# A change to a kernel

A Trainium2 kernel in Tile for eight cores. Each change is traced through the code before it is run; then its result is given, and at the end why.

## The reference

~~~python
import math
import jax, jax.numpy as jnp
from jax import lax
import numpy as np
D_MODEL = 1024
BATCH = 1
SEQ = 512
DEPTH = 2
HEAD_DIM = 64
N_HEADS_DSWA = 8
DSWA_GROUPS = ((128, 1), (512, 4), (2048, 16))
N_HEADS_DIFF = 4
DIFF_VDIM = 2 * HEAD_DIM
WIDTH_DSWA = N_HEADS_DSWA * HEAD_DIM
WIDTH_DIFF = N_HEADS_DIFF * DIFF_VDIM
MIX_WIDTH = WIDTH_DSWA + WIDTH_DIFF
IN_SPLITS = (WIDTH_DSWA,) * 4 + (WIDTH_DIFF,) * 4
IN_COLS = sum(IN_SPLITS)
ROPE_THETA = 500000.0
ROPE_DIM = HEAD_DIM // 4
PLE_DIM = 256
Q_BLOCK = 128
RMS_EPS = 1e-6
SUBLN_EPS = 1e-5
kernel_name = "hymba_dswa_diffattn_ple"
def rmsnorm(x, g, eps=RMS_EPS):
    xf = x.astype(jnp.float32)
    y = xf * lax.rsqrt(jnp.mean(xf * xf, axis=-1, keepdims=True) + eps)
    return (y * g.astype(jnp.float32)).astype(x.dtype)
def rope_partial(x, pos):
    half = ROPE_DIM // 2
    inv = jnp.power(ROPE_THETA, -jnp.arange(half, dtype=jnp.float32) * (2.0 / ROPE_DIM))
    ang = pos.astype(jnp.float32)[:, None] * inv[None, :]
    cos, sin = jnp.cos(ang), jnp.sin(ang)
    xr = x[..., :ROPE_DIM].astype(jnp.float32)
    x1, x2 = xr[..., :half], xr[..., half:]
    rot = jnp.concatenate([x1 * cos - x2 * sin, x2 * cos + x1 * sin], axis=-1).astype(x.dtype)
    return jnp.concatenate([rot, x[..., ROPE_DIM:]], axis=-1)
def dilated_window_group(q, k, v, window, dilation):
    b, h, s, dh = q.shape
    w = window // dilation
    unit = w * dilation
    sp = -(-s // unit) * unit
    L = sp // dilation
    nb = L // w
    def to_blocks(t):
        t = jnp.pad(t, ((0, 0), (0, 0), (0, sp - s), (0, 0)))
        t = t.reshape(b, h, L, dilation, dh).swapaxes(2, 3)
        return t.reshape(b, h, dilation, nb, w, dh)
    def with_prev(t):
        prev = jnp.pad(t[:, :, :, :-1], ((0, 0), (0, 0), (0, 0), (1, 0), (0, 0), (0, 0)))
        return jnp.concatenate([prev, t], axis=4)
    qb = to_blocks(q)
    kc = with_prev(to_blocks(k))
    vc = with_prev(to_blocks(v))
    sc = jnp.einsum('bhrnqd,bhrnkd->bhrnqk', qb, kc).astype(jnp.float32) * (dh ** -0.5)
    i = jnp.arange(w)[:, None]
    j = jnp.arange(2 * w)[None, :]
    dist = w + i - j
    band = (dist >= 0) & (dist <= w)
    mask = band[None] & ((jnp.arange(nb)[:, None, None] > 0) | (j >= w)[None])
    sc = jnp.where(mask, sc, -jnp.inf)
    m = jnp.max(sc, axis=-1, keepdims=True)
    e = jnp.exp(sc - m)
    den = jnp.sum(e, axis=-1)
    o = jnp.einsum('bhrnqk,bhrnkd->bhrnqd', e, vc.astype(jnp.float32)) / den[..., None]
    lse = m[..., 0] + jnp.log(den)
    def from_blocks(t):
        rest = t.shape[5:]
        t = t.reshape((b, h, dilation, L) + rest).swapaxes(2, 3)
        return t.reshape((b, h, sp) + rest)[:, :, :s]
    return from_blocks(o), from_blocks(lse)
def dilated_attention(q, k, v):
    outs, lses = [], []
    for window, dilation in DSWA_GROUPS:
        o, lse = dilated_window_group(q, k, v, window, dilation)
        outs.append(o)
        lses.append(lse)
    wts = jax.nn.softmax(jnp.stack(lses, axis=0), axis=0)
    return jnp.sum(wts[..., None] * jnp.stack(outs, axis=0), axis=0).astype(q.dtype)
def diff_attention(q, k, v, lam, lambda_init, subln_gain):
    b, h, _, s, dh = q.shape
    nq = s // Q_BLOCK
    qb = q.reshape(b, h, 2, nq, Q_BLOCK, dh).transpose(3, 0, 1, 2, 4, 5)
    kpos = jnp.arange(s)
    def block(args):
        qblk, idx = args
        qpos = idx * Q_BLOCK + jnp.arange(Q_BLOCK)
        sc = jnp.einsum('bhcqd,bhckd->bhcqk', qblk, k).astype(jnp.float32) * (dh ** -0.5)
        causal = kpos[None, :] <= qpos[:, None]
        pr = jax.nn.softmax(jnp.where(causal, sc, -jnp.inf), axis=-1)
        a = pr[:, :, 0] - lam * pr[:, :, 1]
        return jnp.einsum('bhqk,bhkd->bhqd', a.astype(v.dtype), v)
    o = lax.map(block, (qb, jnp.arange(nq)))
    o = o.transpose(1, 2, 0, 3, 4).reshape(b, h, s, DIFF_VDIM)
    return rmsnorm(o, subln_gain, SUBLN_EPS) * (1.0 - lambda_init)
def hybrid_layer(h, p_i, layer_idx, norm_gain, w_in, w_out, lq1, lk1, lq2, lk2,
                 subln_gain, ple_norm_gain, w_ple_gate, w_ple):
    b, s, _ = h.shape
    pos = jnp.arange(s)
    u = rmsnorm(h, norm_gain) @ w_in
    qa, ka, va, ga, qd, kd, vd, gd = jnp.split(u, list(np.cumsum(IN_SPLITS)[:-1]), axis=-1)
    def heads_a(t):
        return t.reshape(b, s, N_HEADS_DSWA, HEAD_DIM).transpose(0, 2, 1, 3)
    qa_h = rope_partial(heads_a(qa), pos)
    ka_h = rope_partial(heads_a(ka), pos)
    oa = dilated_attention(qa_h, ka_h, heads_a(va))
    oa = oa.transpose(0, 2, 1, 3).reshape(b, s, WIDTH_DSWA)
    def heads_b(t):
        return t.reshape(b, s, N_HEADS_DIFF, 2, HEAD_DIM).transpose(0, 2, 3, 1, 4)
    qd_h = rope_partial(heads_b(qd), pos)
    kd_h = rope_partial(heads_b(kd), pos)
    vd_h = vd.reshape(b, s, N_HEADS_DIFF, DIFF_VDIM).transpose(0, 2, 1, 3)
    lambda_init = 0.8 - 0.6 * math.exp(-0.3 * layer_idx)
    lam = (jnp.exp(jnp.sum(lq1.astype(jnp.float32) * lk1.astype(jnp.float32)))
           - jnp.exp(jnp.sum(lq2.astype(jnp.float32) * lk2.astype(jnp.float32)))
           + lambda_init)
    od = diff_attention(qd_h, kd_h, vd_h, lam, lambda_init, subln_gain)
    od = od.transpose(0, 2, 1, 3).reshape(b, s, WIDTH_DIFF)
    y = jnp.concatenate([oa * jax.nn.silu(ga), od * jax.nn.silu(gd)], axis=-1) @ w_out
    h = h + y
    gate = jax.nn.sigmoid(rmsnorm(h, ple_norm_gain) @ w_ple_gate)
    return h + (p_i @ w_ple) * gate
def setup_float32(seed: int = 0) -> dict:
    key = jax.random.key(0)
    ks = jax.random.split(key, 16)
    f32 = jnp.float32
    nrm = lambda k, shape, scale: jax.random.normal(k, shape, f32) * scale
    return {
        "x": nrm(ks[0], (BATCH, SEQ, D_MODEL), 1.0),
        "p": nrm(ks[1], (DEPTH, BATCH, SEQ, PLE_DIM), 1.0),
        "attn_norm_gain": 1.0 + nrm(ks[2], (DEPTH, D_MODEL), 0.02),
        "w_in": nrm(ks[3], (DEPTH, D_MODEL, IN_COLS), D_MODEL ** -0.5),
        "w_out": nrm(ks[4], (DEPTH, MIX_WIDTH, D_MODEL), MIX_WIDTH ** -0.5),
        "lambda_q1": nrm(ks[5], (DEPTH, HEAD_DIM), 0.1),
        "lambda_k1": nrm(ks[6], (DEPTH, HEAD_DIM), 0.1),
        "lambda_q2": nrm(ks[7], (DEPTH, HEAD_DIM), 0.1),
        "lambda_k2": nrm(ks[8], (DEPTH, HEAD_DIM), 0.1),
        "subln_gain": 1.0 + nrm(ks[9], (DEPTH, DIFF_VDIM), 0.02),
        "ple_norm_gain": 1.0 + nrm(ks[10], (DEPTH, D_MODEL), 0.02),
        "w_ple_gate": nrm(ks[11], (DEPTH, D_MODEL, D_MODEL), D_MODEL ** -0.5),
        "w_ple": nrm(ks[12], (DEPTH, PLE_DIM, D_MODEL), 0.5 * PLE_DIM ** -0.5),
        "final_norm_gain": 1.0 + nrm(ks[13], (D_MODEL,), 0.02),
    }
def reference_float32(x, p, attn_norm_gain, w_in, w_out, lambda_q1, lambda_k1, lambda_q2,
              lambda_k2, subln_gain, ple_norm_gain, w_ple_gate, w_ple, final_norm_gain):
    h = x
    for i in range(DEPTH):
        h = hybrid_layer(h, p[i], i, attn_norm_gain[i], w_in[i], w_out[i],
                         lambda_q1[i], lambda_k1[i], lambda_q2[i], lambda_k2[i],
                         subln_gain[i], ple_norm_gain[i], w_ple_gate[i], w_ple[i])
    return rmsnorm(h, final_norm_gain)
_drawn_inputs = setup_float32
def setup_float32(seed=0):
    import zlib
    import numpy as np
    out = dict(_drawn_inputs(seed))
    spreads = {}
    factors = {'attn_norm_gain': 3.275,
     'subln_gain': 6.817,
     'ple_norm_gain': 8.0,
     'final_norm_gain': 2.745}
    for name, (base, spread) in spreads.items():
        noise = np.random.default_rng([zlib.crc32(name.encode()), seed]).standard_normal(out[name].shape)
        drawn = base * np.exp(spread * noise) if base else spread * noise
        out[name] = __import__('jax').numpy.asarray(drawn.astype(out[name].dtype))
    for name, factor in factors.items():
        out[name] = (out[name] * factor).astype(out[name].dtype)
    return out
def setup_inputs():
    return {k: jnp.asarray(v).astype(jnp.bfloat16) for k, v in setup_float32(0).items()}
def reference(**inputs):
    out = reference_float32(**{k: v.astype(jnp.float32) for k, v in inputs.items()})
    return jax.tree.map(lambda v: v.astype(jnp.bfloat16), out)
~~~

## The kernel

This version passes the check below. Lines that stand in the diff are not repeated here, as marked.

~~~python
import math
import ml_dtypes
import numpy as np
import concourse.bass as bass
from concourse import mybir
BF = mybir.dt.bfloat16
HF = mybir.dt.float16
F32 = mybir.dt.float32
ACT = mybir.ActivationFunctionType
OP = mybir.AluOpType
AX = mybir.AxisListType
GROUPS = [list(range(8))]
S, D, L = 512, 1024, 2
NBF = ml_dtypes.bfloat16
def input_shard_spec():
    ax = ("core_a", "core_b", "hbm")
    return {"x": (None, ax, None), "p": (None, None, ax, None)}
def _log_scale():
    best = None
    for m in range(128, 256):
        a = np.float64(m) / 128.0
        b2, b3 = (np.float64(NBF(np.log(c) / a)) for c in (2.0, 3.0))
        err = max(abs(a * b2 - np.log(2.0)), abs(a * b3 - np.log(3.0)))
        if best is None or err < best[0]:
            best = (err, a, b2, b3)
    return best[1:]
def _constants():
    q = np.arange(128)[:, None]
    dist = 384 + q - np.arange(512)[None, :]
    count = (
        ((dist >= 0) & (dist <= 128)).astype(int)
        + ((dist >= 0) & (dist % 4 == 0))
        + ((dist >= 0) & (dist % 16 == 0))
    )
    alpha, b2, b3 = _log_scale()
    mask_a = np.select([count == 1, count == 2, count == 3], [0.0, b2, b3], -1e30)
    tri = np.where(np.arange(128)[None, :] <= q, 0.0, -1e30)
    eye = np.eye(128)
    rot = np.zeros((128, 128))
    inv = 500000.0 ** (-np.arange(8) * (2.0 / 16))
    ang = np.arange(S)[None, :] * inv[:, None]
    cos, sin = np.ones((128, S)), np.zeros((128, S))
    for b in (0, 64):
        for i in range(8):
            rot[b + i + 8, b + i] = -1.0
            rot[b + i, b + i + 8] = 1.0
        for o in (0, 8):
            cos[b + o : b + o + 8] = np.cos(ang)
            sin[b + o : b + o + 8] = np.sin(ang)
    cols = [eye, eye * alpha, rot, tri, mask_a]
    return np.concatenate(cols, axis=1).astype(NBF), np.concatenate([cos, sin], axis=1).astype(np.float16)
def kernel(tc, ins, outs):
    nc = tc.nc
    out = outs[0]
    c_bf, c_hf = _constants()
    const_d = nc.inline_tensor(c_bf, name="consts")
    trig_d = nc.inline_tensor(c_hf, name="trig")
    par = np.zeros((8, 128, 2), np.float32)
    for c in range(8):
        par[c, :, c % 2] = 1.0
    par_d = nc.inline_tensor(par, name="parity")
    with (
# ... lines 63 to 86 stand in the diff
        )
        nc.scalar.dma_start(
            out=gains[16:32, :], in_=ins["ple_norm_gain"].rearrange("l (k p) -> (l k) p", p=128)
        )
        nc.scalar.dma_start(
            out=gains[32:40, :], in_=ins["final_norm_gain"].rearrange("(k p) -> k p", p=128)
# ... lines 93 to 128 stand in the diff
        nc.vector.memset(ones_v[:], 1.0 / 128)
# ... lines 130 to 296 stand in the diff
                nc.scalar.activation(rv[:].rearrange("p h t -> p (h t)"), lnv[:], ACT.Exp, scale=-0.5)
                gg = sb.tile([128, 4, 64], F32, name="gg", tag="gg")
# ... lines 299 to 331 stand in the diff
~~~

## The check

Each version is built for the chip and then run in the instruction-level simulator with its race detector on. The run must end, and the outputs must be finite and agree with the reference within bounds. A version can fail by a data race, a semaphore race, a deadlock, NaN or inf, wrong values, a read of memory that it has not written, or a refusal by the build. The simulator fills memory that was never written with NaN and refuses most reads of bytes that still belong to an earlier tile. Tile gives a tile its slot at its first write; tiles of one tag take their slots in the order in which the code first writes them, while other ready work may be reordered; a deadlock over slots is found when the kernel is built.

## Change 1, to the kernel above

~~~diff
--- before.py
+++ after.py
@@ -63,24 +63,22 @@
         tc.sbuf_pool(name="w", bufs=1) as wp,
         tc.sbuf_pool(name="sb", bufs=1) as sb,
         tc.sbuf_pool(name="sm", bufs=4) as sm,
-        tc.psum_pool(name="acc", bufs=1) as pacc,
-        tc.psum_pool(name="ps", bufs=4) as pps,
+        tc.psum_pool(name="o", bufs=1) as po_,
+        tc.psum_pool(name="s", bufs=3) as ps_,
+        tc.psum_pool(name="t", bufs=3) as pt_,
     ):
         pid = nc.partition_id()
         odd = pid % 2
+        def ps(shape, dt=F32, name="s"):
+            return ps_.tile(shape, dt, name=name, tag="s")
+        def pt(shape, dt=F32, name="t"):
+            return pt_.tile(shape, dt, name=name, tag="t")
         xo = wp.tile([64, D], BF, name="xo")
         nc.sync.dma_start(out=xo[:], in_=ins["x"][0])
         cst = wp.tile([128, 1024], BF, name="cst")
         nc.scalar.dma_start(out=cst[:], in_=const_d[:, :])
-        trig = wp.tile([128, 1024], HF, name="trig")
-        nc.scalar.dma_start(out=trig[:], in_=trig_d[:, :])
         eye, aeye, rot, tri = (cst[:, 128 * i : 128 * i + 128] for i in range(4))
         mask_a = cst[:, 512:1024]
-        cos, sin = trig[:, 0:512], trig[:, 512:1024]
-        parity = wp.tile([128, 2], F32, name="parity")
-        nc.sync.dma_start(
-            out=parity[:], in_=par_d[bass.ds(pid, 1)].rearrange("a p c -> (a p) c")
-        )
         gains = wp.tile([42, 128], BF, name="gains")
         nc.scalar.dma_start(
             out=gains[0:16, :], in_=ins["attn_norm_gain"].rearrange("l (k p) -> (l k) p", p=128)
@@ -93,36 +91,49 @@
         )
         nc.scalar.dma_start(out=gains[40:42, 0:64], in_=ins["subln_gain"][:, 64:128])
         nc.scalar.dma_start(out=gains[40:42, 64:128], in_=ins["subln_gain"][:, 0:64])
-        wq, wv, wg, wo, wpg, wpl = [], [], [], [], [], []
-        for l in range(L):
-            w64 = ins["w_in"][l].rearrange("(k p) (g c) -> p k g c", p=128, c=64)
-            q_ = wp.tile([128, 8, 4, 64], BF, name=f"wq{l}")
+        wq = [wp.tile([128, 8, 4, 64], BF, name=f"wq{l}") for l in range(L)]
+        wv = [wp.tile([128, 8, 192], BF, name=f"wv{l}") for l in range(L)]
+        wg = [wp.tile([128, 8, 128], BF, name=f"wg{l}") for l in range(L)]
+        wo = [wp.tile([128, 8, D], BF, name=f"wo{l}") for l in range(L)]
+        wpg = [wp.tile([128, 8, D], BF, name=f"wpg{l}") for l in range(L)]
+        wpl = [wp.tile([128, 2, D], BF, name=f"wpl{l}") for l in range(L)]
+        w64 = [ins["w_in"][l].rearrange("(k p) (g c) -> p k g c", p=128, c=64) for l in range(L)]
+        def gate(ap):
+            nc.gpsimd.memset(ap, 0.0)
+        def head_cols(l, g):
+            return w64[l][:, :, bass.ds(g, 1), :].rearrange("p k g c -> p k (g c)")
+        def load_q(l):
             for i, seg in enumerate((0, 4, 1, 5)):
-                nc.sync.dma_start(out=q_[:, :, i, :], in_=w64[:, :, bass.ds(8 * seg + pid, 1), :].rearrange("p k g c -> p k (g c)"))
-            v_ = wp.tile([128, 8, 192], BF, name=f"wv{l}")
+                nc.sync.dma_start(out=wq[l][:, :, i, :], in_=head_cols(l, 8 * seg + pid))
+        def load_vg(l):
             for i, g in enumerate((16 + pid, 49 + pid - odd, 48 + pid - odd)):
-                nc.sync.dma_start(out=v_[:, :, 64 * i : 64 * i + 64], in_=w64[:, :, bass.ds(g, 1), :].rearrange("p k g c -> p k (g c)"))
-            g_ = wp.tile([128, 8, 128], BF, name=f"wg{l}")
+                nc.sync.dma_start(out=wv[l][:, :, 64 * i : 64 * i + 64], in_=head_cols(l, g))
             for i, g in enumerate((24 + pid + 32 * odd, 56 + pid - 32 * odd)):
-                nc.sync.dma_start(out=g_[:, :, 64 * i : 64 * i + 64], in_=w64[:, :, bass.ds(g, 1), :].rearrange("p k g c -> p k (g c)"))
-            o_ = wp.tile([128, 8, D], BF, name=f"wo{l}")
+                nc.sync.dma_start(out=wg[l][:, :, 64 * i : 64 * i + 64], in_=head_cols(l, g))
+        def load_out(l):
+            nc.sync.dma_start(out=wpl[l][:], in_=ins["w_ple"][l].rearrange("(k p) c -> p k c", p=128))
             src = ins["w_out"][l].rearrange("(k p) c -> p k c", p=128)
-            nc.sync.dma_start(out=o_[:, 0:4, :], in_=src[:, 0:4, :])
-            nc.sync.dma_start(out=o_[0:64, 4:8, :], in_=src[64:128, 4:8, :])
-            nc.sync.dma_start(out=o_[64:128, 4:8, :], in_=src[0:64, 4:8, :])
-            pg_ = wp.tile([128, 8, D], BF, name=f"wpg{l}")
+            for k in range(4):
+                nc.sync.dma_start(out=wo[l][:, k, :], in_=src[:, k, :])
+            for k in range(4, 8, 2):
+                nc.sync.dma_start(out=wo[l][0:64, k : k + 2, :], in_=src[64:128, k : k + 2, :])
+                nc.sync.dma_start(out=wo[l][64:128, k : k + 2, :], in_=src[0:64, k : k + 2, :])
             src = ins["w_ple_gate"][l].rearrange("(k p) c -> p k c", p=128)
-            nc.sync.dma_start(out=pg_[:, 0:4, :], in_=src[:, 0:4, :])
-            nc.sync.dma_start(out=pg_[:, 4:8, :], in_=src[:, 4:8, :])
-            pl_ = wp.tile([128, 2, D], BF, name=f"wpl{l}")
-            nc.sync.dma_start(out=pl_[:], in_=ins["w_ple"][l].rearrange("(k p) c -> p k c", p=128))
-            for lst, t in zip((wq, wv, wg, wo, wpg, wpl), (q_, v_, g_, o_, pg_, pl_)):
-                lst.append(t)
+            for k in range(8):
+                nc.sync.dma_start(out=wpg[l][:, k, :], in_=src[:, k, :])
+        load_q(0)
+        trig = wp.tile([128, 1024], HF, name="trig")
+        nc.scalar.dma_start(out=trig[:], in_=trig_d[:, :])
+        cos, sin = trig[:, 0:512], trig[:, 512:1024]
+        parity = wp.tile([128, 2], F32, name="parity")
+        nc.sync.dma_start(
+            out=parity[:], in_=par_d[bass.ds(pid, 1)].rearrange("a p c -> (a p) c")
+        )
         po = wp.tile([64, L, 256], BF, name="po")
-        nc.scalar.dma_start(out=po[:], in_=ins["p"].rearrange("l b s d -> s (l b) d"))
+        nc.sync.dma_start(out=po[:], in_=ins["p"].rearrange("l b s d -> s (l b) d"))
         lamv = wp.tile([128, 4, L, 64], BF, name="lamv")
         for i, n in enumerate(("lambda_q1", "lambda_k1", "lambda_q2", "lambda_k2")):
-            nc.scalar.dma_start(out=lamv[:, i], in_=ins[n][:, :].unsqueeze(0).to_broadcast([128, L, 64]))
+            nc.sync.dma_start(out=lamv[:, i], in_=ins[n][:, :].unsqueeze(0).to_broadcast([128, L, 64]))
         ones_d = wp.tile([128, 128], BF, name="ones_d")
         nc.vector.memset(ones_d[:], 1.0 / D)
         ones_v = wp.tile([128, 128], BF, name="ones_v")
@@ -130,167 +141,240 @@
         eps = wp.tile([128, 2], F32, name="eps")
         nc.vector.memset(eps[:, 0:1], 1e-6)
         nc.vector.memset(eps[:, 1:2], 1e-5)
-        gt_ps = pps.tile([128, 42], BF, name="gt_ps", tag="ps")
+        zero = wp.tile([128, 512], BF, name="zero")
+        nc.vector.memset(zero[:], 0.0)
+        nc.scalar.preload_act_table_set("natural_log_exp_and_others")
+        xt_ps = ps([128, 8, 64], BF)
+        for k in range(8):
+            nc.tensor.transpose(xt_ps[:, k, :], xo[:, 128 * k : 128 * k + 128], eye[0:64, 0:64])
+        h = wp.tile([128, 8, 64], F32, name="h0")
+        nc.vector.tensor_copy(out=h[:], in_=xt_ps[:])
+        gt_ps = pt([128, 42], BF)
         nc.tensor.transpose(gt_ps[:], gains[:], eye[0:42, 0:42])
         gt = wp.tile([128, 42], F32, name="gt")
         nc.vector.tensor_copy(out=gt[:], in_=gt_ps[:])
-        prod = wp.tile([128, 2, L, 64], F32, name="prod")
-        nc.vector.tensor_tensor(out=prod[:], in0=lamv[:, 0::2], in1=lamv[:, 1::2], op=OP.mult)
-        lsum = wp.tile([128, 2, L], F32, name="lsum")
-        nc.vector.tensor_reduce(out=lsum[:], in_=prod[:], axis=AX.X, op=OP.add)
-        lexp = wp.tile([128, 2, L], F32, name="lexp")
-        nc.scalar.activation(lexp[:], lsum[:], ACT.Exp)
-        nlam = wp.tile([128, L], F32, name="nlam")
-        nc.vector.tensor_tensor(out=nlam[:], in0=lexp[:, 1], in1=lexp[:, 0], op=OP.subtract)
-        sgain = wp.tile([128, L], F32, name="sgain")
-        for l in range(L):
-            li = 0.8 - 0.6 * math.exp(-0.3 * l)
-            nc.vector.tensor_scalar_add(nlam[:, l : l + 1], nlam[:, l : l + 1], -li)
-            nc.vector.tensor_scalar_mul(sgain[:, l : l + 1], gt[:, 40 + l : 41 + l], 1.0 - li)
-        pt_ps = pps.tile([128, L, 2, 64], BF, name="pt_ps", tag="ps")
-        for l in range(L):
-            for k in range(2):
-                nc.tensor.transpose(pt_ps[:, l, k, :], po[:, l, 128 * k : 128 * k + 128], eye[0:64, 0:64])
-        pt = wp.tile([128, L, 2, 64], BF, name="pt")
-        nc.vector.tensor_copy(out=pt[:], in_=pt_ps[:])
-        xt_ps = pps.tile([128, 8, 64], BF, name="xt_ps", tag="ps")
-        for k in range(8):
-            nc.tensor.transpose(xt_ps[:, k, :], xo[:, 128 * k : 128 * k + 128], eye[0:64, 0:64])
-        h = wp.tile([128, 8, 64], F32, name="h0")
-        nc.scalar.copy(h[:], xt_ps[:])
-        hn_all = [wp.tile([128, 8, 8, 64], HF, name=f"hn_all{l}") for l in range(L)]
+        hn_all = [wp.tile([128, 2, 8, 4, 64], HF, name=f"hn_all{l}") for l in range(L)]
         mix_in = [wp.tile([128, 8, 2, 64], HF, name=f"mix_in{l}") for l in range(L)]
         fin_all = wp.tile([64, 8, D], BF, name="fin_all")
-        def rstd(src, n):
-            sq = sb.tile([128, 8, 64], BF, name="sq", tag="sq")
-            nc.scalar.activation(sq[:], src[:], ACT.Square)
-            ms = pps.tile([128, 64], F32, name="ms", tag="ps")
-            for k in range(8):
+        def bc4(ap):
+            return ap.unsqueeze(1).to_broadcast([128, 4, 64])
+        def col4(col):
+            return gt[:, col : col + 4].unsqueeze(2).to_broadcast([128, 4, 64])
+        def squares(sq, src, hh):
+            nc.scalar.activation(sq[:, 4 * hh : 4 * hh + 4], src[:, 4 * hh : 4 * hh + 4], ACT.Square)
+        def mean_sq(ms, sq, hh):
+            for k in range(4 * hh, 4 * hh + 4):
                 nc.tensor.matmul(ms[:], lhsT=ones_d[:], rhs=sq[:, k, :], start=k == 0, stop=k == 7)
+        def rsqrt(ms):
             ln = sm.tile([128, 64], F32, name="ln", tag="ln")
             nc.scalar.activation(ln[:], ms[:], ACT.Ln, bias=eps[:, 0:1])
             r = sm.tile([128, 64], F32, name="r", tag="r")
             nc.scalar.activation(r[:], ln[:], ACT.Exp, scale=-0.5)
             return r
-        def bc8(ap):
-            return ap.unsqueeze(1).to_broadcast([128, 8, 64])
-        def gained(src, col):
+        def normed(src, col, dt=HF):
+            sq = sb.tile([128, 8, 64], BF, name="sq", tag="sq")
             hg = sb.tile([128, 8, 64], F32, name="hg", tag="hg")
-            nc.vector.tensor_tensor(out=hg[:], in0=src[:], in1=gt[:, col : col + 8].unsqueeze(2).to_broadcast([128, 8, 64]), op=OP.mult)
-            return hg
-        def normed(src, col, name, dt=HF):
-            r = rstd(src, name)
-            hg = gained(src, col)
             hn = sb.tile([128, 8, 64], dt, name="hn", tag="hn")
-            nc.vector.tensor_tensor(out=hn[:], in0=hg[:], in1=bc8(r[:]), op=OP.mult)
-            return hn
+            ms = pt([128, 64])
+            for hh in range(2):
+                squares(sq, src, hh)
+                mean_sq(ms, sq, hh)
+            for hh in range(2):
+                ks = slice(4 * hh, 4 * hh + 4)
+                nc.vector.tensor_tensor(out=hg[:, ks], in0=src[:, ks], in1=col4(col + 4 * hh), op=OP.mult)
+            r = rsqrt(ms)
+            for hh in range(2):
+                ks = slice(4 * hh, 4 * hh + 4)
+                nc.vector.tensor_tensor(out=hn[:, ks], in0=hg[:, ks], in1=bc4(r[:]), op=OP.mult)
+                yield hn[:, ks]
         with tc.collective(
             replica_groups=GROUPS,
             shared_outs=[t[:] for t in (*hn_all, *mix_in, fin_all)],
-            sems=5,
+            sems=8,
         ) as cc:
             for l in range(L):
-                hn = normed(h, 8 * l, f"a{l}")
                 A = hn_all[l]
-                cc.remote_dma_broadcast_einops(
-                    A[:].rearrange("p r k t -> p r (k t)"), hn[:].rearrange("p k t -> p (k t)"),
-                    remote_sem=cc.sems[2 * l], repeat="R p f -> S p R f",
-                )
-                cc.wait_inc(cc.sems[2 * l], 16, acquire=[A[:]])
-                e_ps = pps.tile([128, 8, 64], F32, name="e_ps", tag="ps")
-                for m in range(8):
-                    for k in range(2):
-                        nc.tensor.matmul(e_ps[:, m, :], lhsT=wpl[l][:, k, 128 * m : 128 * m + 128], rhs=pt[:, l, k, :], start=k == 0, stop=k == 1)
-                e = sb.tile([128, 8, 64], F32, name="e", tag="e")
-                nc.scalar.mul(e[:], e_ps[:], 0.5)
-                rots = []
-                for j, sc in ((0, 0.125), (2, 1.0)):
-                    ps = pacc.tile([128, 512], F32, name=f"qk{j}", tag=f"p{j}")
-                    for k in range(8):
-                        nc.tensor.matmul(ps[:], lhsT=wq[l][:, k, j : j + 2, :], rhs=A[:, :, k, :], start=k == 0, stop=k == 7)
+                for hh, part in enumerate(normed(h, 8 * l)):
+                    cc.remote_dma_broadcast_einops(
+                        A[:, hh].rearrange("p r k t -> p r (k t)"), part.rearrange("p k t -> p (k t)"),
+                        remote_sem=cc.sems[3 * l + hh], repeat="R p f -> S p R f",
+                    )
+                nc.scalar.preload_act_table_set("exp_and_others")
+                if l == 0:
+                    gate(wv[0][:, 0, 0:1])
+                    load_vg(0)
+                else:
+                    gate(wpl[l][:, 0, 0:1])
+                load_out(l)
+                if l == 0:
+                    prod = wp.tile([128, 2, L, 64], F32, name="prod")
+                    nc.vector.tensor_tensor(out=prod[:], in0=lamv[:, 0::2], in1=lamv[:, 1::2], op=OP.mult)
+                    lsum = wp.tile([128, 2, L], F32, name="lsum")
+                    nc.vector.tensor_reduce(out=lsum[:], in_=prod[:], axis=AX.X, op=OP.add)
+                    lexp = wp.tile([128, 2, L], F32, name="lexp")
+                    nc.scalar.activation(lexp[:], lsum[:], ACT.Exp)
+                    nlam = wp.tile([128, L], F32, name="nlam")
+                    nc.vector.tensor_tensor(out=nlam[:], in0=lexp[:, 1], in1=lexp[:, 0], op=OP.subtract)
+                    sgain = wp.tile([128, L], F32, name="sgain")
+                    for i in range(L):
+                        li = 0.8 - 0.6 * math.exp(-0.3 * i)
+                        nc.vector.tensor_scalar_add(nlam[:, i : i + 1], nlam[:, i : i + 1], -li)
+                        nc.vector.tensor_scalar_mul(sgain[:, i : i + 1], gt[:, 40 + i : 41 + i], 1.0 - li)
+                    pt_ps = ps([128, L, 2, 64], BF)
+                    for i in range(L):
+                        for k in range(2):
+                            nc.tensor.transpose(pt_ps[:, i, k, :], po[:, i, 128 * k : 128 * k + 128], eye[0:64, 0:64])
+                    ptok = wp.tile([128, L, 2, 64], BF, name="ptok")
+                    nc.vector.tensor_copy(out=ptok[:], in_=pt_ps[:])
+                h_hi = sb.tile([128, 8, 64], BF, name="h_hi", tag="h_hi")
+                nc.vector.tensor_copy(out=h_hi[:], in_=h[:])
+                h_lo = sb.tile([128, 8, 64], BF, name="h_lo", tag="h_lo")
+                nc.vector.tensor_tensor(out=h_lo[:], in0=h[:], in1=h_hi[:], op=OP.subtract)
+                at = sb.tile([128, 8, 8, 64], HF, name="at", tag="at")
+                qk = [ps([128, 512]) for _ in range(2)]
+                for hh in range(2):
+                    cc.wait_inc(cc.sems[3 * l + hh], 16, acquire=[A[:, hh]])
+                    nc.vector.tensor_copy(out=at[:, 4 * hh : 4 * hh + 4], in_=A[:, hh].rearrange("p r k t -> p k r t"))
+                    for j in range(2):
+                        for k in range(4):
+                            kk = 4 * hh + k
+                            nc.tensor.matmul(qk[j][:], lhsT=wq[l][:, kk, 2 * j : 2 * j + 2, :], rhs=A[:, hh, :, k, :], start=kk == 0, stop=kk == 7)
+                vps = po_.tile([128, 4, 256], F32, name="vps", tag="o")
+                def v_proj(bs):
+                    for b in bs:
+                        for k in range(8):
+                            nc.tensor.matmul(vps[:, b, 0:192], lhsT=at[:, k, 2 * b : 2 * b + 2, :], rhs=wv[l][:, k, :], start=k == 0, stop=k == 7)
+                rots, raws = [], []
+                for j, sc in ((0, 0.125), (1, 1.0)):
                     raw = sb.tile([128, 512], HF, name="raw", tag=f"raw{j}")
-                    nc.scalar.mul(raw[:], ps[:], sc)
-                    rps = pps.tile([128, 512], F32, name="rps", tag="ps")
+                    nc.scalar.mul(raw[:], qk[j][:], sc)
+                    raws.append(raw)
+                for j in range(2):
+                    raw = raws[j]
+                    rps = ps([128, 512])
                     nc.tensor.matmul(rps[:], lhsT=rot, rhs=raw[:], start=True, stop=True)
+                    u = sb.tile([128, 512], HF, name="ropeu", tag="ropeu", bufs=2)
+                    nc.vector.tensor_tensor(out=u[:], in0=raw[:], in1=cos, op=OP.mult)
                     t = sb.tile([128, 512], HF, name="ropet", tag="ropet", bufs=2)
                     nc.vector.tensor_tensor(out=t[:], in0=rps[:], in1=sin, op=OP.mult)
-                    u = sb.tile([128, 512], HF, name="ropeu", tag="ropeu", bufs=2)
-                    nc.vector.tensor_tensor(out=u[:], in0=raw[:], in1=cos, op=OP.mult)
                     rr = sb.tile([128, 512], HF, name="roped", tag=f"roped{j}")
                     nc.vector.tensor_tensor(out=rr[:], in0=u[:], in1=t[:], op=OP.add)
                     rots.append(rr)
+                    v_proj((2 * j, 2 * j + 1))
                 qt, kt = rots
-                vps = pacc.tile([128, 4, 256], F32, name="vps", tag="pv")
-                at = sb.tile([128, 8, 8, 64], HF, name="at", tag="at", bufs=1)
-                for k in range(0, 8, 4):
-                    nc.vector.tensor_copy(out=at[:, k : k + 4], in_=A[:, :, k : k + 4, :].rearrange("p r k t -> p k r t"))
-                for b in range(4):
-                    for k in range(8):
-                        nc.tensor.matmul(vps[:, b, 0:192], lhsT=at[:, k, 2 * b : 2 * b + 2, :], rhs=wv[l][:, k, :], start=k == 0, stop=k == 7)
+                vd = sb.tile([128, 4, 128], HF, name="vd", tag="vd")
+                nc.scalar.copy(vd[:], vps[:, :, 64:192])
+                seq = [(i, u_) for i in (3, 2, 1, 0) for u_ in (1, 0)]
+                sps, nms, prs, dens, tpss, ptrs = {}, {}, {}, {}, {}, {}
+                def scores(j):
+                    i, u_ = seq[j]
+                    n = 128 * (i + 1)
+                    rows = slice(64 * u_, 64 * u_ + 64)
+                    s_ = sps[j] = ps([128, 512])
+                    nc.tensor.matmul(s_[:, 0:n], lhsT=qt[rows, 128 * i : n], rhs=kt[rows, 0:n], start=True, stop=u_ == 1)
+                    if u_ == 0:
+                        nc.tensor.matmul(s_[:, 0:n], lhsT=aeye, rhs=mask_a[:, 512 - n : 512], start=False, stop=True)
+                    else:
+                        nc.tensor.matmul(s_[:, n - 128 : n], lhsT=eye, rhs=tri, start=False, stop=True, skip_group_check=True)
+                def softmax(j):
+                    i, u_ = seq[j]
+                    n = 128 * (i + 1)
+                    nm = sm.tile([128, 1], F32, name="nm", tag="nm")
+                    nc.vector.tensor_reduce(out=nm[:], in_=sps[j][:, 0:n], axis=AX.X, op=OP.max, negate=True)
+                    pr = prs[j] = sb.tile([128, 512], HF, name="pr", tag="pr", bufs=4)
+                    den = dens[j] = sm.tile([128, 1], F32, name="den", tag="den")
+                    nc.scalar.activation(pr[:, 0:n], sps[j][:, 0:n], ACT.Exp, bias=nm[:], accum_out=den[:])
+                def transposed(j):
+                    i, u_ = seq[j]
+                    rd = sm.tile([128, 1], F32, name="rd", tag="rd")
+                    nc.vector.reciprocal(rd[:], dens[j][:])
+                    dg = sm.tile([128, 128], HF, name="dg", tag="dg")
+                    nc.vector.tensor_scalar_mul(dg[:], eye, rd[:])
+                    tp = tpss[j] = pt([128, 4, 128])
+                    for b in range(i + 1):
+                        nc.tensor.matmul(tp[:, b, :], lhsT=prs[j][:, 128 * b : 128 * b + 128], rhs=dg[:], start=True, stop=True)
+                def evac(j):
+                    i, u_ = seq[j]
+                    pr_t = ptrs[j] = sb.tile([128, 4, 128], HF, name="ptr", tag="ptr", bufs=4)
+                    if j in (0, 3, 5, 6):
+                        nc.scalar.copy(pr_t[:, 0 : i + 1], tpss[j][:, 0 : i + 1])
+                    else:
+                        nc.vector.tensor_copy(out=pr_t[:, 0 : i + 1], in_=tpss[j][:, 0 : i + 1])
+                send = sb.tile([128, 8, 2, 64], HF, name="send", tag="send")
+                def values(j):
+                    i, u_ = seq[j]
+                    v_ = vd if u_ else va
+                    for b in range(i + 1):
+                        nc.tensor.matmul(ops_[:, u_, 128 * i : 128 * i + 128], lhsT=v_[:, b, :], rhs=ptrs[j][:, b, :], start=b == 0, stop=b == i)
+                    if i % 2 == 0:
+                        o_v = ops_[:, u_, 128 * i : 128 * i + 256].rearrange("p (r t) -> p r t", r=4)
+                        gr = slice(2 * i, 2 * i + 4)
+                        if u_ == 0:
+                            nc.vector.scalar_tensor_tensor(out=send[:, gr, 1, :], in0=o_v, scalar=0.5, in1=sg[:].rearrange("p (r t) -> p r t", r=8)[:, gr], op0=OP.mult, op1=OP.mult)
+                        else:
+                            nc.scalar.copy(send[:, gr, 0, :], o_v)
+                for j in range(3):
+                    scores(j)
+                softmax(0)
+                softmax(1)
                 va = sb.tile([128, 4, 128], HF, name="va", tag="va")
                 for j in range(2):
                     nc.vector.tensor_scalar(out=va[:, :, 64 * j : 64 * j + 64], in0=vps[:, :, 0:64], scalar1=parity[:, j : j + 1], scalar2=parity[:, 1 - j : 2 - j], op0=OP.mult, op1=OP.add)
-                vd = sb.tile([128, 4, 128], HF, name="vd", tag="vd")
-                nc.scalar.copy(vd[:], vps[:, :, 64:192])
-                gps = pacc.tile([128, 512], F32, name="gps", tag="p0")
+                gps = pt([128, 512])
                 for k in range(8):
-                    nc.tensor.matmul(gps[:], lhsT=wg[l][:, k, :], rhs=A[:, :, k, :], start=k == 0, stop=k == 7)
-                th = sb.tile([128, 512], F32, name="th", tag="th")
-                nc.scalar.activation(th[:], gps[:], ACT.Tanh, scale=0.5)
-                sg = sb.tile([128, 512], F32, name="sg", tag="sg")
-                nc.vector.scalar_tensor_tensor(out=sg[:], in0=th[:], scalar=1.0, in1=gps[:], op0=OP.add, op1=OP.mult)
-                send = sb.tile([128, 8, 2, 64], HF, name="send", tag="send")
-                for u_ in range(2):
-                    rows = slice(64 * u_, 64 * u_ + 64)
-                    v_ = va if u_ == 0 else vd
-                    ops_ = pacc.tile([128, 512], F32, name="ops", tag="p2")
-                    for i in range(4):
-                        n = 128 * (i + 1)
-                        sps = pps.tile([128, 512], F32, name="sps", tag="ps")
-                        nc.tensor.matmul(sps[:, 0:n], lhsT=qt[rows, 128 * i : n], rhs=kt[rows, 0:n], start=True, stop=u_ == 1)
-                        if u_ == 0:
-                            nc.tensor.matmul(sps[:, 0:n], lhsT=aeye, rhs=mask_a[:, 512 - n : 512], start=False, stop=True)
-                        else:
-                            nc.tensor.matmul(sps[:, n - 128 : n], lhsT=eye, rhs=tri, start=False, stop=True, skip_group_check=True)
-                        nm = sm.tile([128, 1], F32, name="nm", tag="nm")
-                        nc.vector.tensor_reduce(out=nm[:], in_=sps[:, 0:n], axis=AX.X, op=OP.max, negate=True)
-                        pr = sb.tile([128, 512], HF, name="pr", tag="pr", bufs=3)
-                        den = sm.tile([128, 1], F32, name="den", tag="den")
-                        nc.scalar.activation(pr[:, 0:n], sps[:, 0:n], ACT.Exp, bias=nm[:], accum_out=den[:])
-                        rd = sm.tile([128, 1], F32, name="rd", tag="rd")
-                        nc.vector.reciprocal(rd[:], den[:])
-                        dg = sm.tile([128, 128], HF, name="dg", tag="dg")
-                        nc.vector.tensor_scalar_mul(dg[:], eye, rd[:])
-                        tps = pps.tile([128, 4, 128], F32, name="tps", tag="ps")
-                        for j in range(i + 1):
-                            nc.tensor.matmul(tps[:, j, :], lhsT=pr[:, 128 * j : 128 * j + 128], rhs=dg[:], start=True, stop=True)
-                        ptr = sb.tile([128, 4, 128], HF, name="ptr", tag="ptr", bufs=3)
-                        if i % 2:
-                            nc.scalar.copy(ptr[:, 0 : i + 1], tps[:, 0 : i + 1])
-                        else:
-                            nc.vector.tensor_copy(out=ptr[:, 0 : i + 1], in_=tps[:, 0 : i + 1])
-                        for j in range(i + 1):
-                            nc.tensor.matmul(ops_[:, 128 * i : n], lhsT=v_[:, j, :], rhs=ptr[:, j, :], start=j == 0, stop=j == i)
-                    o_v = ops_[:].rearrange("p (r t) -> p r t", r=8)
-                    if u_ == 0:
-                        nc.vector.scalar_tensor_tensor(out=send[:, :, 1, :], in0=o_v, scalar=0.5, in1=sg[:].rearrange("p (r t) -> p r t", r=8), op0=OP.mult, op1=OP.mult)
-                    else:
-                        nc.scalar.copy(send[:, :, 0, :], o_v)
+                    nc.tensor.matmul(gps[:], lhsT=wg[l][:, k, :], rhs=A[:, k // 4, :, k % 4, :], start=k == 0, stop=k == 7)
+                ops_ = po_.tile([128, 2, 512], F32, name="ops", tag="o")
+                for j in range(8):
+                    transposed(j)
+                    if j + 3 < 8:
+                        scores(j + 3)
+                    if j + 2 < 8:
+                        softmax(j + 2)
+                    if j == 0:
+                        th = sb.tile([128, 512], F32, name="th", tag="th")
+                        nc.scalar.activation(th[:], gps[:], ACT.Tanh, scale=0.5)
+                        sg = sb.tile([128, 512], F32, name="sg", tag="sg")
+                    evac(j)
+                    if j == 1:
+                        nc.vector.scalar_tensor_tensor(out=sg[:], in0=th[:], scalar=1.0, in1=gps[:], op0=OP.add, op1=OP.mult)
+                    if j:
+                        values(j - 1)
+                values(7)
                 M = mix_in[l]
                 cc.remote_dma_broadcast_einops(
                     M[:].rearrange("p r a t -> p r (a t)"), send[:].rearrange("p r a t -> p r (a t)"),
-                    remote_sem=cc.sems[2 * l + 1], rearrange="R p S f -> S p R f",
+                    remote_sem=cc.sems[3 * l + 2], rearrange="R p S f -> S p R f",
                 )
-                cc.wait_inc(cc.sems[2 * l + 1], 16, acquire=[M[:]])
+                nc.scalar.preload_act_table_set("natural_log_exp_and_others")
+                if l + 1 < L:
+                    gate(wq[l + 1][:, 0, 0, 0:1])
+                    load_q(l + 1)
+                    load_vg(l + 1)
+                e_ps = ps([128, 8, 64])
+                for m in range(8):
+                    for k in range(2):
+                        nc.tensor.matmul(e_ps[:, m, :], lhsT=wpl[l][:, k, 128 * m : 128 * m + 128], rhs=ptok[:, l, k, :], start=k == 0, stop=k == 1)
+                e = sb.tile([128, 8, 64], F32, name="e", tag="e")
+                nc.vector.tensor_scalar_mul(e[:], e_ps[:], 0.5)
+                cc.wait_inc(cc.sems[3 * l + 2], 16, acquire=[M[:]])
+                od = sb.tile([128, 4, 64], F32, name="od", tag="od")
+                nc.vector.scalar_tensor_tensor(out=od[:], in0=M[:, 1::2, 0, :], scalar=nlam[:, l : l + 1], in1=M[:, 0::2, 0, :], op0=OP.mult, op1=OP.add)
                 mix = sb.tile([128, 8, 64], HF, name="mix", tag="mix")
                 nc.gpsimd.tensor_copy(out=mix[0:64, 0:4, :], in_=M[0:64, 0::2, 1, :])
-                nc.gpsimd.tensor_copy(out=mix[64:128, 0:4, :], in_=M[64:128, 1::2, 1, :])
-                od = sb.tile([128, 4, 64], F32, name="od", tag="od")
-                nc.vector.scalar_tensor_tensor(out=od[:], in0=M[:, 1::2, 0, :], scalar=nlam[:, l : l + 1], in1=M[:, 0::2, 0, :], op0=OP.mult, op1=OP.add)
+                nc.vector.tensor_copy(out=mix[64:128, 0:4, :], in_=M[64:128, 1::2, 1, :])
                 osq = sb.tile([128, 4, 64], BF, name="osq", tag="osq")
                 nc.scalar.activation(osq[:], od[:], ACT.Square)
-                vs = pps.tile([128, 256], F32, name="vs", tag="ps")
+                yps = ps([128, 8, 64])
+                for i, part in enumerate((h_hi, h_lo)):
+                    nc.tensor.matmul(yps[:].rearrange("p k t -> p (k t)"), lhsT=eye, rhs=part[:].rearrange("p k t -> p (k t)"), start=i == 0, stop=i == 1)
+                def out_proj(ks, ms_):
+                    for m in ms_:
+                        for k in ks:
+                            nc.tensor.matmul(yps[:, m, :], lhsT=wo[l][:, k, 128 * m : 128 * m + 128], rhs=mix[:, k, :], start=False, stop=k % 4 == 3, skip_group_check=True)
+                out_proj(range(4), range(4))
+                vs = pt([128, 256])
                 nc.tensor.matmul(vs[:], lhsT=ones_v[:], rhs=osq[:].rearrange("p h t -> p (h t)"), start=True, stop=True)
+                out_proj(range(4), range(4, 8))
                 lnv = sb.tile([128, 256], F32, name="lnv", tag="lnv")
                 nc.scalar.activation(lnv[:], vs[:], ACT.Ln, bias=eps[:, 1:2])
                 rv = sb.tile([128, 4, 64], F32, name="rv", tag="rv")
@@ -299,33 +383,50 @@
                 nc.vector.scalar_tensor_tensor(out=gg[0:64], in0=od[0:64], scalar=sgain[0:64, l : l + 1], in1=M[0:64, 1::2, 1, :], op0=OP.mult, op1=OP.mult)
                 nc.vector.scalar_tensor_tensor(out=gg[64:128], in0=od[64:128], scalar=sgain[64:128, l : l + 1], in1=M[64:128, 0::2, 1, :], op0=OP.mult, op1=OP.mult)
                 nc.vector.tensor_tensor(out=mix[:, 4:8, :], in0=gg[:], in1=rv[:], op=OP.mult)
-                yps = pps.tile([128, 8, 64], F32, name="yps", tag="ps")
-                for m in range(8):
-                    for k in range(8):
-                        nc.tensor.matmul(yps[:, m, :], lhsT=wo[l][:, k, 128 * m : 128 * m + 128], rhs=mix[:, k, :], start=k == 0, stop=k == 7)
+                out_proj(range(4, 8), range(8))
                 h1 = sb.tile([128, 8, 64], F32, name="h1", tag="h1")
-                nc.vector.tensor_tensor(out=h1[:], in0=yps[:], in1=h[:], op=OP.add)
                 hg = sb.tile([128, 8, 64], BF, name="hgb", tag="hgb")
-                nc.vector.tensor_tensor(out=hg[:], in0=h1[:], in1=gt[:, 16 + 8 * l : 24 + 8 * l].unsqueeze(2).to_broadcast([128, 8, 64]), op=OP.mult)
-                r = rstd(h1, f"p{l}")
-                zps = pps.tile([128, 8, 64], F32, name="zps", tag="ps")
-                for m in range(8):
-                    for k in range(8):
-                        nc.tensor.matmul(zps[:, m, :], lhsT=wpg[l][:, k, 128 * m : 128 * m + 128], rhs=hg[:, k, :], start=k == 0, stop=k == 7)
+                sq = sb.tile([128, 8, 64], BF, name="sq", tag="sq")
+                ms = pt([128, 64])
+                zps = ps([128, 8, 64])
+                nc.tensor.matmul(zps[:].rearrange("p k t -> p (k t)"), lhsT=eye, rhs=zero[:], start=True, stop=True)
+                for hh in range(2):
+                    ks = slice(4 * hh, 4 * hh + 4)
+                    nc.vector.tensor_tensor(out=hg[:, ks], in0=yps[:, ks], in1=col4(16 + 8 * l + 4 * hh), op=OP.mult)
+                    squares(sq, yps, hh)
+                    for m in range(8):
+                        for k in range(4 * hh, 4 * hh + 4):
+                            nc.tensor.matmul(zps[:, m, :], lhsT=wpg[l][:, k, 128 * m : 128 * m + 128], rhs=hg[:, k, :], start=False, stop=k % 4 == 3, skip_group_check=True)
+                        if m % 4 == 3 and hh == 1:
+                            if m == 3:
+                                mean_sq(ms, sq, 0)
+                                mean_sq(ms, sq, 1)
+                nc.vector.tensor_copy(out=h1[:], in_=yps[:])
+                r = rsqrt(ms)
+                nc.scalar.preload_act_table_set("exp_and_others")
+                h2 = sb.tile([128, 8, 64], F32, name="h2", tag="h2", bufs=2)
                 z = sb.tile([128, 8, 64], F32, name="z", tag="z")
-                nc.vector.tensor_tensor(out=z[:], in0=zps[:], in1=bc8(r[:]), op=OP.mult)
                 tz = sb.tile([128, 8, 64], F32, name="tz", tag="tz")
-                nc.scalar.activation(tz[:], z[:], ACT.Tanh, scale=0.5)
-                f = sb.tile([128, 512], F32, name="f", tag="f")
-                nc.vector.scalar_tensor_tensor(out=f[:], in0=tz[:].rearrange("p k t -> p (k t)"), scalar=1.0, in1=e[:].rearrange("p k t -> p (k t)"), op0=OP.add, op1=OP.mult)
-                h = sb.tile([128, 8, 64], F32, name="h2", tag="h2", bufs=2)
-                nc.vector.tensor_tensor(out=h[:].rearrange("p k t -> p (k t)"), in0=h1[:].rearrange("p k t -> p (k t)"), in1=f[:], op=OP.add)
-            hn = normed(h, 32, "f", BF)
-            fps = pps.tile([64, D], BF, name="fps", tag="ps")
-            for k in range(8):
-                nc.tensor.transpose(fps[:, 128 * k : 128 * k + 128], hn[:, k, :], eye)
+                f = sb.tile([128, 8, 64], F32, name="f", tag="f")
+                for hh in range(2):
+                    ks = slice(4 * hh, 4 * hh + 4)
+                    nc.vector.tensor_tensor(out=z[:, ks], in0=zps[:, ks], in1=bc4(r[:]), op=OP.mult)
+                    nc.scalar.activation(tz[:, ks], z[:, ks], ACT.Tanh, scale=0.5)
+                nc.scalar.preload_act_table_set("natural_log_exp_and_others")
+                for hh in range(2):
+                    ks = slice(4 * hh, 4 * hh + 4)
+                    nc.vector.scalar_tensor_tensor(out=f[:, ks], in0=tz[:, ks], scalar=1.0, in1=e[:, ks], op0=OP.add, op1=OP.mult)
+                    nc.vector.tensor_tensor(out=h2[:, ks], in0=h1[:, ks], in1=f[:, ks], op=OP.add)
+                h = h2
             fo = wp.tile([64, D], BF, name="fo")
-            nc.vector.tensor_copy(out=fo[:], in_=fps[:])
-            cc.remote_dma_broadcast_einops(fin_all[:], fo[:], remote_sem=cc.sems[4], repeat="R p f -> S p R f")
-            cc.wait_inc(cc.sems[4], 16, acquire=[fin_all[:]])
-        nc.sync.dma_start(out=out[0].rearrange("(r p) d -> p r d", p=64), in_=fin_all[:])
+            for hh, part in enumerate(normed(h, 32, BF)):
+                fps = ps([64, 512], BF)
+                for k in range(4):
+                    nc.tensor.transpose(fps[:, 128 * k : 128 * k + 128], part[:, k, :], eye)
+                cols = slice(512 * hh, 512 * hh + 512)
+                (nc.scalar.copy if hh else nc.vector.tensor_copy)(fo[:, cols], fps[:])
+                cc.remote_dma_broadcast_einops(fin_all[:, :, cols], fo[:, cols], remote_sem=cc.sems[6 + hh], repeat="R p f -> S p R f")
+            for hh in range(2):
+                cols = slice(512 * hh, 512 * hh + 512)
+                cc.wait_inc(cc.sems[6 + hh], 16, acquire=[fin_all[:, :, cols]])
+                (nc.scalar if hh else nc.sync).dma_start(out=out[0].rearrange("(r p) d -> p r d", p=64)[:, :, cols], in_=fin_all[:, :, cols])
~~~

### Trace

1. The diff in order.
 - Pools: PSUM tags `"s"` (3), `"t"` (3), `"o"` (1) replace `acc`/`ps`, with helpers `ps()` and `pt()`.
 - Loads: weight tiles are created first, then filled by `load_q`, `load_vg`, `load_out`; `gate()` writes one element per partition by GpSimd. `po` and `lamv` move to the sync queue.
 - Setup: adds `zero`, moves the lambda work and `ptok` into layer 0, and makes `normed` a generator of halves.
 - `hn_all` becomes `[128, 2, 8, 4, 64]`; `sems=8`, indexed `3*l+hh`, `3*l+2`, `6+hh`.
 - Attention becomes a software pipeline over eight (i, u_) pairs.
 - The tail seeds `yps` with `h_hi`, `h_lo`, seeds `zps` with zeros, and splits the epilogue and final send into halves.

2. PSUM banks. `vps [128,4,256]` and `ops_ [128,2,512]` in fp32 are 4096 B, two banks. Each `"s"` and `"t"` tile is at most 2048 B. Then 2 + 3 + 3 = 8 banks, all that the Trainium skill's PSUM page gives. Every matmul output stays in one bank: `vps[:, b, 0:192]` has b 0, 1 in the first and 2, 3 in the second.

3. SBUF, per partition, small tiles rounded to 32 B. `wp`: xo, cst, trig 6144; parity 32; gains 256; wq 8192; wv 6144; wg 4096; wo 32768; wpg 32768; wpl 8192; po, lamv 2048; ones 512; eps 32; zero 1024; h0 2048; gt 192; prod 1024; four small tiles 128; ptok 512; hn_all 16384; mix_in 4096; fin_all 16384; fo 2048. Sum 145024.
 `sb`: sq 1024, hg 2048, hn 1024, h_hi and h_lo 2048, at 8192, raw 2048, ropeu, ropet and roped 6144, vd and va 2048, pr 4096, ptr 4096, send 2048, th and sg 4096, e 2048, od and mix 2048, osq 512, lnv, rv and gg 3072, h1 2048, hgb 1024, h2 4096, z, tz and f 6144. Sum 59904.
 `sm`: ln and r 2048, dg 1024, nm, den and rd 384. Sum 3456.
 The total is 208384 B against about 212992 B (208 KiB usable, by the Trainium skill's SBUF page). It fits with about 4,400 B left; the margin is thin.

4. Can tag `"s"` deadlock? qk0 and qk1 take slots A and B, rps0 takes C. rps1 needs one free: `nc.scalar.mul(raw[:], qk[j][:], sc)` for both j precedes it, so A is free. sps0..2 follow once raw1 and both `t` products are read. `scores(3)` in trip 0 needs sps0 released by `softmax(0)`, written before the loop. `scores(4)` in trip 1 needs sps1, released by `softmax(1)`. `scores(7)` in trip 4 needs sps4, read by `softmax(4)` in trip 2. Then e_ps, yps and zps are three tiles; e_ps is read before the exchange. No cycle.

5. Tag `"t"`: gps, tp0 and tp1 fill three slots. tp2 in trip 2 takes one released by `evac(0)` in trip 0; gps is released by `sg` in trip 1, which needs only `th` and gps. Trip 7 needs `evac(4)` at the latest. Tag `"o"`: ops_ is first written by `values(0)` in trip 1; vps is read by `vd` and `va` before the loop. Closed.

6. SBUF rotation. `pr` has 4 slots; trip j holds j, j+1, j+2. `den` is the same. `ptr` is written in trip j and read in trip j+1. `values` uses `va`, `sg`, `ops_` as late-bound names: all are assigned before `values(0)`, and `sg` is written in trip 1, first read in `values(3)`, called in trip 4.

7. Does `send` get every element? seq is (3,1),(3,0),(2,1),(2,0),(1,1),(1,0),(0,1),(0,0). `values(2)`, i=2, u_=1 copies columns 256..511 into groups 4..7; i=3 was finished by `values(0)`. `values(3)` does the same for u_=0. `values(6)` and `values(7)` cover columns 0..255, groups 0..3. All of `[8, 2]` is written. Could a `start` clear a partial sum? u_ selects the bank, and in each bank groups i = 3, 2, 1, 0 finish one after another, so the bits cleared belong to finished sums, whose data stays.

8. `yps` accumulation. The eye matmul on `h_hi` with start covers all 512 columns, so every bit is set; `h_lo` adds; then `out_proj` has `start=False` for k 0..3 and 4..7 over all eight m. Each m gets every k once. `stop` clears nothing, per the PSUM page. Result: h_hi + h_lo + projection; the residue left by two bf16 parts is about 2^-16 relative. `zps` is seeded by eye × `zero` over 512 columns, then both halves of k add for every m. `ms` is a separate `"t"` bank with one start at k=0 and stop at k=7. Sound.

9. Indices of A. Sender half hh holds k = 4hh..4hh+3 from `hn[:, ks]`; the receiver slot is `A[:, hh]`, r, k, t. Readers: `A[:, hh, :, k, :]` with `kk = 4 * hh + k`; `at[:, 4*hh:4*hh+4]` from `"p r k t -> p k r t"`; `A[:, k // 4, :, k % 4, :]`. All agree. `wq` order (qa, qd, ka, kd) with `2*j : 2*j+2` gives q then k, as the old j of 0 and 2.

10. Semaphores. l=0 uses 0, 1, 2; l=1 uses 3, 4, 5; the end uses 6, 7. That is eight, each with one broadcast and one `wait_inc(..., 16)`, the same count per broadcast as before. Each wait follows its own broadcast, and no broadcast that a wait needs depends on that wait. A fresh destination per layer means nothing early is overwritten.

11. Gates. `gate(wv[0][:, 0, 0:1])` is covered by the first `load_vg` DMA; `gate(wpl[l][:, 0, 0:1])` by the first DMA in `load_out(1)`; `gate(wq[l+1][:, 0, 0, 0:1])` by i=0 of `load_q`. The memset and DMA overlap, so Tile orders them, and the zero never survives. Could a weight be read unwritten? wq[0]: `load_q(0)`; wv/wg[0]: `load_vg(0)`; wpl, wo, wpg: `load_out(l)` in both layers; wq, wv, wg[1]: in layer 0. All come before their readers.
 The `wo` loads cover k 0..3 whole, then k 4..7 with partition halves swapped, as before.

12. Legality. GpSimd touches only SBUF (`mix[0:64]`, memsets). DVE instructions take at most one PSUM operand: `hg` reads yps with gt, `z` reads zps with r. Transposes write bf16 into bf16 tiles with even runs. Two engines reading yps are serialized per bank by Tile. `gg` halves keep equal start partitions for both inputs. `preload_act_table_set` names: the set with ln is asked for before Ln, and exp_and_others, with exp and tanh, before Exp and Tanh; whether the builder treats it more strictly is not visible.

13. The end. `fps [64,512]` bf16 per half, four transposes each; both halves of `fo` are written before their sends. `fin_all[:, :, cols]` is disjoint by half, each acquired by its own wait before its output DMA. `h1` is copied from yps before `h2` uses it, and `h2` has two slots.

14. Nothing found fails. The riskiest new access is the accumulation into `yps` with `start=False`; it is closed by the eye matmul `start=i == 0` over the full bank. What remains is the SBUF margin of about 4,400 B and the unseen behaviour of the table preload. Forecast: the version is expected to pass.

Verdict before the run: it passes the check (chance of passing: 83 in 100).

### Result

The version passed the check.

## Why change 1 passed

A near version gave wrong values:

~~~text
AssertionError: relative error 8.381876e-01 > 2e-2
assert 0.8381876218068379 < 0.02
~~~

From that version to this one:

~~~diff
--- before.py
+++ after.py
@@ -142,4 +142,6 @@
         nc.vector.memset(eps[:, 0:1], 1e-6)
         nc.vector.memset(eps[:, 1:2], 1e-5)
+        zero = wp.tile([128, 512], BF, name="zero")
+        nc.vector.memset(zero[:], 0.0)
         nc.scalar.preload_act_table_set("natural_log_exp_and_others")
         xt_ps = ps([128, 8, 64], BF)
@@ -225,4 +227,8 @@
                     ptok = wp.tile([128, L, 2, 64], BF, name="ptok")
                     nc.vector.tensor_copy(out=ptok[:], in_=pt_ps[:])
+                h_hi = sb.tile([128, 8, 64], BF, name="h_hi", tag="h_hi")
+                nc.vector.tensor_copy(out=h_hi[:], in_=h[:])
+                h_lo = sb.tile([128, 8, 64], BF, name="h_lo", tag="h_lo")
+                nc.vector.tensor_tensor(out=h_lo[:], in0=h[:], in1=h_hi[:], op=OP.subtract)
                 at = sb.tile([128, 8, 8, 64], HF, name="at", tag="at")
                 qk = [ps([128, 512]) for _ in range(2)]
@@ -360,8 +366,10 @@
                 nc.scalar.activation(osq[:], od[:], ACT.Square)
                 yps = ps([128, 8, 64])
+                for i, part in enumerate((h_hi, h_lo)):
+                    nc.tensor.matmul(yps[:].rearrange("p k t -> p (k t)"), lhsT=eye, rhs=part[:].rearrange("p k t -> p (k t)"), start=i == 0, stop=i == 1)
                 def out_proj(ks, ms_):
                     for m in ms_:
                         for k in ks:
-                            nc.tensor.matmul(yps[:, m, :], lhsT=wo[l][:, k, 128 * m : 128 * m + 128], rhs=mix[:, k, :], start=k == 0, stop=k % 4 == 3, skip_group_check=k >= 4)
+                            nc.tensor.matmul(yps[:, m, :], lhsT=wo[l][:, k, 128 * m : 128 * m + 128], rhs=mix[:, k, :], start=False, stop=k % 4 == 3, skip_group_check=True)
                 out_proj(range(4), range(4))
                 vs = pt([128, 256])
@@ -382,16 +390,17 @@
                 ms = pt([128, 64])
                 zps = ps([128, 8, 64])
+                nc.tensor.matmul(zps[:].rearrange("p k t -> p (k t)"), lhsT=eye, rhs=zero[:], start=True, stop=True)
                 for hh in range(2):
                     ks = slice(4 * hh, 4 * hh + 4)
-                    nc.vector.tensor_tensor(out=h1[:, ks], in0=yps[:, ks], in1=h[:, ks], op=OP.add)
-                    nc.vector.tensor_tensor(out=hg[:, ks], in0=h1[:, ks], in1=col4(16 + 8 * l + 4 * hh), op=OP.mult)
-                    squares(sq, h1, hh)
+                    nc.vector.tensor_tensor(out=hg[:, ks], in0=yps[:, ks], in1=col4(16 + 8 * l + 4 * hh), op=OP.mult)
+                    squares(sq, yps, hh)
                     for m in range(8):
                         for k in range(4 * hh, 4 * hh + 4):
-                            nc.tensor.matmul(zps[:, m, :], lhsT=wpg[l][:, k, 128 * m : 128 * m + 128], rhs=hg[:, k, :], start=k == 0, stop=k % 4 == 3, skip_group_check=k >= 4)
+                            nc.tensor.matmul(zps[:, m, :], lhsT=wpg[l][:, k, 128 * m : 128 * m + 128], rhs=hg[:, k, :], start=False, stop=k % 4 == 3, skip_group_check=True)
                         if m % 4 == 3 and hh == 1:
                             if m == 3:
                                 mean_sq(ms, sq, 0)
                                 mean_sq(ms, sq, 1)
+                nc.vector.tensor_copy(out=h1[:], in_=yps[:])
                 r = rsqrt(ms)
                 nc.scalar.preload_act_table_set("exp_and_others")
~~~

`yps` and `zps` are most at risk. Each is one 2 KiB bank holding eight m groups whose k sums are split: k 0 to 3 runs for every m before k 4 to 7 runs for any.

The deciding rule is from the Trainium skill's PSUM page: a start matmul clears the written bits of the whole bank, over the quadrants that it writes. A later matmul without start overwrites where the bit is clear.

The near version used `start=k == 0` once per m. The last start, at m = 7, left the bits of m 0 to 6 clear. Their k = 4 matmul therefore replaced the first half-sum; only m = 7 added. The same happened in `zps`. `skip_group_check=k >= 4` stood on the second-half matmuls, and the result was finite: relative error 8.381876e-01. The message names no tile; by the printed lines both sites lose the first half-sums of m 0 to 6.

The passing version opens each bank once. The `h_hi` matmul, with `start=i == 0`, covers all 512 columns of `yps`; the `zero` matmul, with `start=True`, does so for `zps`. Every bit is then set, and all projection matmuls carry `start=False`. The sums stay right because `h_hi` plus `h_lo` supplies the residual that `h1` formerly added, and `zero` adds nothing.

On a chip. No chip run of this version is shown, and a pass in the simulator leaves that open.

The trace in hindsight. The forecast was right. Step 8 decided it: one start over 512 columns sets every bit, and all later matmuls add. Step 14 rightly named that access as the riskiest.

Step 4 is false in "e_ps is read before the exchange": the `M` broadcast is written before `e_ps`, which is read before `cc.wait_inc(cc.sems[3 * l + 2], 16, acquire=[M[:]])`. Its conclusion stands.

Step 12 is false in "exp_and_others, with exp and tanh, before Exp and Tanh": the Exp in `rsqrt` and the one writing `rv` follow the preload of `natural_log_exp_and_others`, a set that also holds exp.

The sums of step 3 recount to 208384 B, with about 4,400 B left. The result settles that the build accepts the space and that the preloads pass the check.

To carry over. When a change splits the contraction of several accumulation groups that share one PSUM bank, check that no group's start falls between another group's first and last matmul; one start over all the columns, followed only by adding matmuls, meets that.
